# A change to a kernel

A Trainium2 kernel in raw Bass. Each change is traced through the code before it is run; then its result is given, and at the end why.

## The inputs

From the reference program:

~~~python
D_MODEL = 1024
BATCH = 1
SEQ = 512
DEPTH = 1
ROPE_THETA = 500000.0
NORM_EPS = 1e-6
BLOCK_Q = 128
MLA_HEADS = 8
MLA_NOPE_DIM = 64
MLA_ROPE_DIM = 32
MLA_QK_DIM = MLA_NOPE_DIM + MLA_ROPE_DIM
MLA_V_DIM = 64
MLA_Q_RANK = 384
MLA_KV_RANK = 256
MLA_WIDTH = MLA_HEADS * MLA_V_DIM
DIFF_HEADS = 4
DIFF_HEAD_DIM = 64
DIFF_V_DIM = 2 * DIFF_HEAD_DIM
DIFF_ROT_DIM = DIFF_HEAD_DIM // 4
DIFF_QK_WIDTH = DIFF_HEADS * 2 * DIFF_HEAD_DIM
DIFF_WIDTH = DIFF_HEADS * DIFF_V_DIM
N_BRANCHES = 2
IN_SIZES = (MLA_Q_RANK, MLA_KV_RANK, MLA_ROPE_DIM, DIFF_QK_WIDTH, DIFF_QK_WIDTH, DIFF_WIDTH, N_BRANCHES * D_MODEL)
IN_WIDTH = MLA_Q_RANK + MLA_KV_RANK + MLA_ROPE_DIM + 2 * DIFF_QK_WIDTH + DIFF_WIDTH + N_BRANCHES * D_MODEL
FFN_HIDDEN = ((-(-8 * D_MODEL // 3) + 255) // 256) * 256
CHUNK = 64
EPS = 1e-6
ATT_HEADS = 16
ATT_KV_HEADS = 2
HEAD_DIM = 64
ATT_GROUP = ATT_HEADS // ATT_KV_HEADS
ATT_WIDTH = ATT_HEADS * HEAD_DIM
KV_WIDTH = ATT_KV_HEADS * HEAD_DIM
def setup_inputs(seed=0):
    out = dict(first_inputs(seed))
    for name, value in second_inputs(seed + 1).items():
        if name != "x":
            out[name + "_2"] = value
    return out
def setup_inputs(seed=0):
    import zlib
    import numpy as np
    out = dict(_drawn_inputs(seed))
    spreads = {}
    factors = {'norm_mix_g': 3.063,
     'b_gate': 3.195,
     'mla_q_norm_g': 8.0,
     'mla_kv_norm_g': 8.0,
     'diff_lambda_k1': 8.0,
     'diff_lambda_q2': 8.0,
     'diff_subln_g': 6.647,
     'norm_ffn_g': 3.972,
     'norm_final_g': 2.842,
     'norm_g_2': 3.021,
     'b_merge_2': 24.562,
     'att_sinks_2': 64.0,
     'sg_b_2': 2.905,
     'sg_ln_g_2': 8.0,
     'sg_ln_b_2': 29.666}
    for name, (base, spread) in spreads.items():
        noise = np.random.default_rng([zlib.crc32(name.encode()), seed]).standard_normal(out[name].shape)
        drawn = base * np.exp(spread * noise) if base else spread * noise
        out[name] = __import__('jax').numpy.asarray(drawn.astype(out[name].dtype))
    for name, factor in factors.items():
        out[name] = (out[name] * factor).astype(out[name].dtype)
    return out
~~~

## The kernel

This version passes the check below. Parts that the changes do not touch are left out, as marked.

~~~python
import math
from contextlib import ExitStack
import concourse.bass as bass
from concourse import mybir
ALU = mybir.AluOpType
ACT = mybir.ActivationFunctionType
AX = mybir.AxisListType
F32 = mybir.dt.float32
F32R = mybir.dt.float32r
I32 = mybir.dt.int32
P = 128
S = 512
# ... lines 13 to 17 left out
NEG = -1e30
MH, MN, MR, MV = 8, 64, 32, 64
# ... lines 20 to 22 left out
DH, DD, DV = 4, 64, 128
# ... lines 24 to 26 left out
AH, AG, AD = 16, 2, 64
CHUNK = 64
# ... lines 29 to 69 left out
LAG = 3
# ... lines 71 to 91 left out
MLA_STEPS = 4 * MH + LAG
MLA_STREAM = Stream(U0["dk"], [48] * 4, [0, 0, 2] + [(5, 4, 2, 4)[p % 4] for p in range(3, 4 * MH)] + [5] * LAG)
SPLIT_AT = {14: 0, 20: 1, 27: 2, MLA_STEPS: 3}
DIFF_STEPS = 4 * DH + LAG + 4
DIFF_STREAM = Stream(U0["gate_m"] + 1, [24, 48, 24, 48, 24, 48, 24, 48],
                     [2] * 4 * DH + [4] * LAG + [5, 5, 5, 0])
WIN_PIECES = 32
WIN_STEPS = WIN_PIECES + LAG + 2
# ... lines 100 to 111 left out
def build(nc, A):
    with ExitStack() as ctx:
        def sem(name):
            return ctx.enter_context(nc.semaphore(name))
        def sems(names):
            return [sem(n) for n in names.split()]
        def keep(name, shape, dt=F32):
            return ctx.enter_context(nc.sbuf_tensor(name, shape, dt))
        def overlay(*tensors):
            with ExitStack() as sub:
                return [sub.enter_context(nc.sbuf_tensor(n, s, d)) for n, s, d in tensors]
# ... lines 123 to 128 left out
        ident_r = keep("ident_r", [P, P], F32R)
        causal_r = keep("causal_r", [P, P], F32R)
        window_r = keep("window_r", [P, 2, 2 * P], F32R)
        col, hcol = keep("col", [P, 64]), keep("hcol", [P, 64])
        assert NCOLS <= 64
        small = keep("small", [P, 384])
# ... lines 135 to 159 left out
        with ExitStack() as b2:
            def b2keep(name, shape, dt=F32):
                return b2.enter_context(nc.sbuf_tensor(name, shape, dt))
            def b2share(*tensors):
                with ExitStack() as sub:
                    return [sub.enter_context(nc.sbuf_tensor(n, s, d)) for n, s, d in tensors]
# ... lines 166 to 168 left out
            q_split, k_hi, k_lo, v2, prob2, pt2, a_tok = b2share(
                ("q_split", [P, AH, S], F32R), ("k_hi", [P, AG, S], F32R), ("k_lo", [P, AG, S], F32R),
                ("v2", [P, TT, P], F32), ("prob2", [P, 4, S], F32), ("pt2", [P, 2, S], F32), ("a_tok", [P, 2, S], F32))
# ... lines 172 to 180 left out
        ps_s = ctx.enter_context(nc.psum_tensor("ps_s", [P, 2, S], F32))
        ps_t = ctx.enter_context(nc.psum_tensor("ps_t", [P, S], F32))
        ps_o = ctx.enter_context(nc.psum_tensor("ps_o", [P, S], F32))
        def gain(row, k):
            return gain2[:, k:k + 1] if row == "norm_g_2" else col[:, ROW0[row] + k:ROW0[row] + k + 1]
        def side_bank(k):
            return (ps_s[:, 0, :], ps_s[:, 1, :], ps_t[:, :], ps_o[:, :])[k % 4]
# ... lines 188 to 197 left out
        dsink, esink, den2, rden2 = cut(8), cut(8), cut(8), cut(8)
# ... lines 199 to 217 left out
        dve_chain, act_chain, pool_chain = sems("dve_chain act_chain pool_chain")
# ... lines 219 to 240 left out
        (win_s_full, win_max_made, win_exp_made, win_t_full, win_pt_made, win_pv_done, z_tanh, sink_diff,
         sink_exp, a_kept, a_turned, a_gated, at_hi_made, at_lo_made) = sems(
            "win_s_full win_max_made win_exp_made win_t_full win_pt_made win_pv_done z_tanh sink_diff sink_exp "
            "a_kept a_turned a_gated at_hi_made at_lo_made")
# ... lines 245 to 310 left out
        def _(sp):
# ... lines 312 to 335 left out
            sp.dma_start(pos_i[:, :], A["positions"].broadcast_to([P, S])).then_inc(pos_landed, 16)
            straight(1)
            for i, name in enumerate(("diff_lambda_q1", "diff_lambda_k1", "diff_lambda_q2", "diff_lambda_k2")):
                sp.dma_start(lamv[:, i, :], A[name].broadcast_to([P, DD])).then_inc(lam_landed, 16)
            sp.dma_start(sinkb, A["att_sinks_2"].broadcast_to([P, AH])).then_inc(sink_landed, 16)
# ... lines 341 to 368 left out
            sp.dma_start(gf_b[:, :], A["norm_final_g"].rearrange("(a d) -> a d", a=1).broadcast_to([P, D])
# ... lines 370 to 372 left out
            for u in range(U0["q2"], NU):
                if u == U0["za"] + 1:
                    sp.dma_start(wg_in[:, :, :], A["sg_w_2"].rearrange("a g i j -> i (a g) j")).then_inc(wg_landed, 16)
                if u == U0["u2"] + 2:
                    sp.wait_ge(win_pv_done, WIN_PIECES)
                    sp.wait_ge(a_turned, 8)
                    sp.dma_start(sgb_b[:, :, :].rearrange("p g i -> p (g i)"),
                                 A["sg_b_2"].rearrange("a g i -> a (g i)").broadcast_to([P, D])
                                 ).then_inc(sgb_landed, 16)
                    sp.dma_start(lng_b[:, :], A["sg_ln_g_2"].broadcast_to([P, D])).then_inc(ln_landed, 16)
                    sp.dma_start(lnb_b[:, :], A["sg_ln_b_2"].broadcast_to([P, D])).then_inc(ln_landed, 16)
                if u == U0["wo"]:
                    sp.wait_ge(vs_normed, TT)
                    sp.dma_start(lng_b[:, :], A["final_g_2"].rearrange("(a d) -> a d", a=1).broadcast_to([P, D])
# ... lines 387 to 399 left out
        def _(pool):
# ... lines 401 to 408 left out
            pool.affine_select(out=tmp[:, 0, 0:P], in_=tmp[:, 0, 0:P], compare_op=ALU.is_ge, fill=NEG, base=0,
                               pattern=[[-1, P]], channel_multiplier=1).then_inc(consts_made, 1)
            wv = tmp[:, 1, :].rearrange("p (e n) -> p e n", e=2)
            for e in range(2):
                pool.wait_ge(consts_made, 2 * e + 1)
                pool.memset(wv[CHUNK:P, e, 0:CHUNK], NEG).then_inc(consts_made, 1)
                pool.wait_ge(consts_made, 2 * e + 2)
                pool.memset(wv[0:CHUNK, e, 2 * P - CHUNK:2 * P], NEG).then_inc(consts_made, 1)
# ... lines 417 to 453 left out
        def _(act):
# ... lines 455 to 506 left out
            def diff_q_hi(hd):
                act.wait_ge(d_roped, DH + hd + 1)
                for e in range(2):
                    rr = slice(e * DD, e * DD + DD)
# ... lines 511 to 537 left out
            for k in range(1, 4):
                cc = slice(512 * k, 512 * k + 512)
# ... lines 540 to 600 left out
            NP = 4 * MH
            for p in range(MLA_STEPS + 3):
                if p > LAG and (p - LAG - 1) % 4 == 3 and p - LAG - 1 < NP:
                    h = (p - LAG - 1) // 4
                    rr = slice((h % 2) * MV, (h % 2) * MV + MV)
                    act.wait_ge(pv_done, p - LAG)
                    nc.scalar.activation(om_hi[rr, h // 2, :], ps_o[rr, :], ACT.Copy).then_inc(o_hi_made, 1)
                if LAG <= p < NP + LAG:
                    q = p - LAG
# ... lines 610 to 614 left out
                if p < NP:
# ... lines 616 to 619 left out
                    nc.scalar.activation(prob[:, p % 4, 0:n], ps_s[:, p % 2, 0:n], ACT.Exp,
# ... lines 621 to 638 left out
            NP = 4 * DH
            for p in range(DIFF_STEPS + 1):
                hd, r = (p - LAG - 4) // 4, (p - LAG - 4) % 4
                if 0 <= hd < DH and r == 0:
# ... lines 643 to 646 left out
                    for t in range(TT):
                        c = 4 * (hd % 2) + t
                        nc.scalar.activation(o_sb[:, t * P:(t + 1) * P], ps_o[:, t * P:(t + 1) * P], ACT.Copy,
# ... lines 650 to 655 left out
                if LAG <= p < NP + LAG:
                    q = p - LAG
# ... lines 658 to 662 left out
                if p < NP:
                    n = P * (p % 4 + 1)
                    for e, out in enumerate((prob[:, p % 4, 0:n], p2[:, p % 2, 0:n])):
# ... lines 666 to 672 left out
                        nc.scalar.activation(out, ps_s[:, e, 0:n], ACT.Exp, bias=nmax[:, b:b + 1],
# ... lines 674 to 769 left out
            for i in range(4):
                if i:
                    hi(uq2 + i + 2)
                for m in range(2):
                    n = 2 * i + m
                    act.wait_ge(q2_roped, n + 1)
                    for e in range(2):
                        rr = slice(e * AD, e * AD + AD)
# ... lines 778 to 787 left out
            for g in range(AG):
                for e in range(2):
                    nc.scalar.activation(k_hi[e * AD:e * AD + AD, g, :], kv[g * AD:g * AD + AD, 1, :], ACT.Copy
# ... lines 791 to 797 left out
            NP = WIN_PIECES
            for p in range(WIN_STEPS + 1):
                if LAG <= p < NP + LAG:
                    q = p - LAG
                    act.wait_ge(win_t_full, q + 1)
                    if q >= 2:
                        act.wait_ge(win_pv_done, q - 1)
# ... lines 805 to 810 left out
                if p < NP:
                    b = p // 8
                    act.wait_ge(win_max_made, p + 1)
                    if p >= 4:
                        act.wait_ge(win_t_full, p - 3)
                    for e in range(2):
                        j0 = 0 if b else P
                        j = 16 * (b % 2) + window_head(p % 8, e)
                        nc.scalar.activation(prob2[:, p % 4, e * 256 + j0:e * 256 + 256],
                                             ps_s[:, p % 2, e * 256 + j0:e * 256 + 256], ACT.Exp,
                                             bias=nm2[:, j:j + 1], accum_out=rs2[:, j:j + 1]
                                             ).then_inc(win_exp_made, 1)
                if p >= 1 and (p - 1) % 4 == 3 and p - 1 < NP:
# ... lines 824 to 891 left out
        def _(dve):
            V = nc.vector
            chain = [0]
            def link(ins):
                chain[0] += 1
                ins.then_inc(dve_chain, 1)
                return chain[0]
            def after(n):
                dve.wait_ge(dve_chain, n)
# ... lines 901 to 964 left out
            link(V.tensor_copy(ident_r[:, :], ident[:, :]))
            dve.wait_ge(consts_made, 5)
            link(V.tensor_copy(causal_r[:, :], tmp[:, 0, 0:P]))
            after(link(V.tensor_copy(window_r[:, :, :], tmp[:, 1, :].rearrange("p (e n) -> p e n", e=2))))
# ... lines 969 to 974 left out
            for t in range(TT):
# ... lines 976 to 981 left out
                tb = slice(t * P, (t + 1) * P)
# ... lines 983 to 985 left out
            for k in range(1, 4):
                dve.wait_ge(norm_hi, k + 1)
                cc = slice(512 * k, 512 * k + 512)
# ... lines 989 to 1033 left out
            V.tensor_copy(xr_b[:, :], ps_o[:, :]).then_inc(xr_spread, 1)
            after(link(V.tensor_copy(col[:, 8:NCOLS], ps_s[:, 0, 8:NCOLS])))
            link(V.tensor_tensor(gain2, col[:, ROW0["norm_g_2"]:ROW0["norm_g_2"] + KD], ps_s[:, 0, NCOLS:NROWS], ALU.mult))
# ... lines 1037 to 1063 left out
            rr = slice(MN, MQ)
# ... lines 1065 to 1117 left out
            def diff_q_lo(hd):
                for e in range(2):
                    rr, other = slice(e * DD, e * DD + DD), slice((1 - e) * DD, (1 - e) * DD + DD)
# ... lines 1121 to 1127 left out
            NP = 4 * MH
            for p in range(MLA_STEPS + 3):
                if p < NP:
# ... lines 1131 to 1135 left out
                    V.tensor_reduce(nmax[:, b:b + 1], ps_s[:, p % 2, 0:n], AX.X, ALU.max, negate=True
                                    ).then_inc(max_made, 1)
                if p > LAG and (p - LAG - 1) % 4 == 3 and p - LAG - 1 < NP:
                    h = (p - LAG - 1) // 4
                    rr = slice((h % 2) * MV, (h % 2) * MV + MV)
                    dve.wait_ge(o_hi_made, h + 1)
                    V.tensor_tensor(om_lo[rr, h // 2, :], ps_o[rr, :], om_hi[rr, h // 2, :].bitcast(F32), ALU.subtract
                                    ).then_inc(o_free, 1)
                if 1 <= p <= NP:
# ... lines 1145 to 1183 left out
            NP = 4 * DH
            for p in range(DIFF_STEPS + 1):
                hd, r = (p - LAG - 4) // 4, (p - LAG - 4) % 4
# ... lines 1187 to 1192 left out
                if p < NP:
                    n = P * (p % 4 + 1)
                    for e in range(2):
# ... lines 1196 to 1199 left out
                        V.tensor_reduce(nmax[:, b:b + 1], ps_s[:, e, 0:n], AX.X, ALU.max, negate=True
                                        ).then_inc(diff_max_made, 1)
                if 1 <= p <= NP:
# ... lines 1203 to 1285 left out
            after(link(V.tensor_copy(xr_b[:, :], ps_o[:, :])))
# ... lines 1287 to 1316 left out
            def down_rows(n):
                for t in range(TT):
                    u, cc = ud + 6 * n + 5, slice(512 * n, 512 * n + 512)
# ... lines 1320 to 1334 left out
                        norm_lo_chunk("norm_g_2", 2 * KD, k)
            for k in range(4, KD):
                norm_lo_chunk("norm_g_2", 2 * KD, k)
            lo(U0["q2"] + 1)
            dve.wait_ge(down_squared, 16)
            add_parts(2)
            after(link(V.tensor_scalar(var[:, 0:4], ssq[:, 0:4], 1.0 / D, EPS, ALU.mult, ALU.add)))
            after(link(V.tensor_scalar(var[:, 4:8], var[:, 0:4], EPS, None, ALU.mult)))
            after(link(V.scalar_tensor_tensor(out=var[:, 4:8], in0=ssq[:, 4:8], scalar=1.0 / D, in1=var[:, 4:8],
                                              op0=ALU.mult, op1=ALU.add)))
            rsqrt_of(8, made=3)
            lo(U0["q2"] + 2)
            dve.wait_ge(xr_turned, 3)
            after(link(V.tensor_copy(xr_b[:, :], ps_o[:, :])))
            dve.wait_ge(sincos_made, 3)
            for i in range(2):
                link(V.tensor_tensor(rope2[:, i, :], rope2[:, i, :], xr_b[:, :], ALU.mult))
            after(chain[0])
            def q_rests(n):
                for e in range(2):
                    rr, other = slice(e * AD, e * AD + AD), slice((1 - e) * AD, (1 - e) * AD + AD)
                    dve.wait_ge(q2_hi_made, 2 * n + e + 1)
                    V.tensor_tensor(q_split[other, 2 * n + e, :], prob2[rr, n % 2, :],
                                    q_split[rr, 2 * n + e, :].bitcast(F32), ALU.subtract).then_inc(q2_lo_made, 1)
            dve.wait_ge(norm_turned, 3 * KD)
            for i in range(4):
                u = U0["q2"] + i
                if i:
                    lo(u + 2)
                for m in range(2):
                    n = 2 * i + m
                    if n >= 2:
                        dve.wait_ge(q2_lo_made, 2 * (n - 1))
                    rope_bank(u, m, prob2[:, m, :], rope2, swap8, AD ** -0.5, q2_roped, n + 1)
                    if n:
                        q_rests(n - 1)
            u = U0["kv2"]
            rope_bank(u, 0, kv[:, 1, :], rope2, swap8, 1.0, k_roped, 1)
            q_rests(7)
            def normed(dst, u, m):
                V.tensor_tensor(dst, bank(u, m), xr_b[:, :], ALU.mult).then_inc(bank_free, 1)
            normed(kv[:, 0, :], u, 1)
            def z_bank(m, n):
                dve.wait_ge(z_tanh, n + 1)
                V.scalar_tensor_tensor(out=gu[:, n, :], in0=tmp[:, m, :], scalar=1.0, in1=gu[:, n, :], op0=ALU.add,
                                       op1=ALU.mult).then_inc(z_gated, 1)
            for i in range(4):
                u = U0["za"] + i
                lo(u + 1)
                if i == 0:
                    dve.wait_ge(v_turned, 1)
                    V.tensor_copy(v2[:, :, :], ps_t[:, :].rearrange("p (t n) -> p t n", t=TT)).then_inc(v2_made, 1)
                    for g in range(AG):
                        dve.wait_ge(k_hi_made, 2 * g + 2)
                        for e in range(2):
                            V.tensor_tensor(k_lo[e * AD:e * AD + AD, g, :], kv[g * AD:g * AD + AD, 1, :],
                                            k_hi[g * AD:g * AD + AD, g, :].bitcast(F32), ALU.subtract
                                            ).then_inc(k_lo_made, 1)
                V.scalar_tensor_tensor(out=res[:, i, :], in0=res[:, i, :], scalar=rstd[:, i:i + 1], in1=gf_b[:, :],
                                       op0=ALU.mult, op1=ALU.mult).then_inc(x3_made, 1)
                for m in range(2):
                    normed(gz[:, 2 * i + m, :], u, m)
                if i == 3:
                    dve.wait_ge(x3_made, TT)
                    for hb in range(2):
                        dve.wait_ge(wg_turned, hb + 1)
                        link(V.tensor_copy(wg_t[:, 4 * hb:4 * hb + 4, :],
                                           (ps_t, ps_o)[hb][:, :].rearrange("p (g n) -> p g n", g=4)))
                    after(chain[0])
                    V.memset(wg_t[CHUNK:P, :, 0:CHUNK], 0.0).then_inc(wg_made, 1)
            NP = WIN_PIECES
            dve.wait_ge(sink_landed, 16)
            after(link(V.tensor_scalar(nsinkb, sinkb, -1.0, None, ALU.mult)))
            for p in range(WIN_STEPS + 2):
                if p >= LAG + 2 and (p - LAG - 2) % 4 == 3 and p - LAG - 2 < NP:
                    g8 = (p - LAG - 2) // 4
                    b, c0 = g8 // 2, 4 * (g8 % 2)
                    dve.wait_ge(a_turned, g8 + 1)
                    if g8 == 0:
                        dve.wait_ge(za_made, KD)
# ... lines 1415 to 1420 stand in the diff
                    j = 16 * (b % 2) + h
# ... lines 1422 to 1427 stand in the diff
                if p >= 1 and (p - 1) % 4 == 3 and p - 1 < NP:
                    g8 = (p - 1) // 4
                    jj = 16 * (g8 // 2 % 2) + 8 * (g8 % 2)
                    if g8:
                        dve.wait_ge(sink_exp, g8)
                    V.tensor_tensor(dsink, sinkb[:, 8 * (g8 % 2):8 * (g8 % 2) + 8], nm2[:, jj:jj + 8], ALU.add
                                    ).then_inc(sink_diff, 1)
                if p >= LAG and (p - LAG) % 4 == 3 and p - LAG < NP:
                    g8 = (p - LAG) // 4
                    jj = 16 * (g8 // 2 % 2) + 8 * (g8 % 2)
# ... lines 1438 to 1449 stand in the diff
                    normed(gu[:, 2 * (u - U0["zs"]) + m, :], u, m)
                for h in range(2):
                    for u in WIN_STREAM.started(p - 3 - h):
                        lo_half(u + 1, h)
            for i in range(4):
                u = U0["u2"] + i
                lo(u + 1)
                for m in range(2):
                    dve.wait_ge(z_gated, KD) if i == 0 else dve.wait_ge(u_gated, 2 * i + m - 1)
                    normed(tmp[:, m, :], u, m)
                for m in range(2):
                    c = 2 * i + m
                    dve.wait_ge(gelu_made, c + 1)
                    V.scalar_tensor_tensor(out=gu[:, c, :], in0=tmp[:, m, :], scalar=0.5, in1=gu[:, c, :],
                                           op0=ALU.mult, op1=ALU.mult).then_inc(u_gated, 1)
                for c in (2 * i, 2 * i + 1):
                    dve.wait_ge(at_hi_made, c + 1)
                    V.tensor_tensor(at_lo[:, c, :], gz[:, c, :], at_hi[:, c, :].bitcast(F32), ALU.subtract
                                    ).then_inc(at_lo_made, 1)
            for i in range(4):
                u = U0["vs"] + i
                lo(u + 1)
                for t in range(TT if i % 2 else 0):
                    n = 4 * (i // 2) + t
                    dve.wait_ge(gelu_made, 8 + n + 1)
                    V.tensor_reduce(vsum[:, n:n + 1], vs[:, t, 512 * (i // 2):512 * (i // 2) + 512], AX.X, ALU.add
                                    ).then_inc(bank_free, 1)
            dve.wait_ge(bank_free, freed(U0["ga"] - 1, 3))
            after(link(V.tensor_reduce(mean, vsum[:, 0:8].rearrange("p (i t) -> p t i", i=2), AX.X, ALU.add)))
            after(link(V.tensor_scalar(mean, mean, 1.0 / D, None, ALU.mult)))
            V.tensor_scalar(nmean, mean, -1.0, None, ALU.mult).then_inc(vs_summed, 1)
            lo(U0["ga"] + 1)
            def layer_norm(t):
                c0 = link(V.tensor_scalar(vs[:, t, :], vs[:, t, :], mean[:, t:t + 1], rstd[:, t:t + 1], ALU.subtract,
                                          ALU.mult))
                after(c0)
                after(link(V.tensor_tensor(vs[:, t, :], vs[:, t, :], lng_b[:, :], ALU.mult)))
                V.tensor_tensor(vs[:, t, :], vs[:, t, :], lnb_b[:, :], ALU.add).then_inc(vs_normed, 1)
            dve.wait_ge(vs_squared, TT)
            rsqrt(TT, 1.0 / D)
            dve.wait_ge(ln_landed, 32)
            for i in range(4):
                u = U0["ga"] + i
                if i:
                    lo(u + 1)
                layer_norm(i)
                dve.wait_ge(at_lo_made, KD)
                for m in range(2):
                    normed(gz[:, 2 * i + m, :], u, m)
            for i in range(4):
                u = U0["att"] + i
                lo(u + 1)
                for m in range(2):
                    c = 2 * i + m
                    dve.wait_ge(sig_made, c + 1)
                    V.tensor_tensor(gz[:, c, :], bank(u, m), gz[:, c, :], ALU.mult).then_inc(bank_free, 1)
            dve.wait_ge(sgb_landed, 16)
            for g in range(8):
                if g % 2 == 0:
                    lo(U0["gs"] + g // 2 + 1)
                dve.wait_ge(mix_full, g + 1)
                tb = tmp[:, g % 2, :]
                if g >= 2:
                    dve.wait_ge(sg_lo_made, g - 1)
                after(link(V.tensor_tensor(tb.rearrange("p (b n) -> p b n", b=TT),
                                           side_bank(g).rearrange("p (b n) -> p b n", b=TT),
                                           sgb_b[:, g:g + 1, :].broadcast_to([P, TT, P]), ALU.add)))
                V.tensor_tensor(tb, tb, gu[:, g, :], ALU.mult).then_inc(mix_gated, 1)
                dve.wait_ge(sg_hi_made, g + 1)
                V.tensor_tensor(at_lo[:, g, :], tb, at_hi[:, g, :].bitcast(F32), ALU.subtract).then_inc(sg_lo_made, 1)
                normed(gu[:, g, :], U0["gs"] + g // 2, g % 2)
            for i in range(4):
                u = U0["sgo"] + i
                lo(u + 1)
                for m in range(2):
                    c = 2 * i + m
                    dve.wait_ge(sig_made, KD + c + 1)
                    V.tensor_tensor(gu[:, c, :], bank(u, m), gu[:, c, :], ALU.mult).then_inc(bank_free, 1)
                    dve.wait_ge(bank_free, freed(u, m))
                    V.tensor_tensor(gu[:, c, :], gu[:, c, :], gz[:, c, :], ALU.add).then_inc(y_sum, 1)
# ... lines 1530 to 1532 left out
            for i in range(4):
# ... lines 1534 to 1538 left out
                for t in range(TT if i % 2 else 0):
                    cc = slice(512 * (i // 2), 512 * (i // 2) + 512)
# ... lines 1541 to 1547 left out
        def _(pe):
            T = nc.tensor
# ... lines 1550 to 1556 left out
            def unit(u, s, bank_slot, due, kind, k, w, acts, a=0, b=None, chunk_waits=None, w_by_chunk=False,
# ... lines 1558 to 1570 left out
                for i, n in enumerate(order):
# ... lines 1572 to 1582 left out
                    if kind == "F":
                        ins = T.matmul(ps_mm[:, 2 * bank_slot + m, :], wt[:, kk, m * P:(m + 1) * P],
                                       acts[ap][:, kk, :], start=(r == 0), stop=(r == per - 1),
                                       skip_group_check=chunk_waits is not None)
                    else:
                        tt, r2 = r // (3 * k), r % (3 * k)
                        t = 2 * m + tt
                        ins = T.matmul(ps_mm[:, 2 * bank_slot + m, tt * w:(tt + 1) * w],
# ... lines 1591 to 1596 left out
            def wide_unit(u, acts, chunk_waits=None, w_by_chunk=False, token_done=None):
# ... lines 1598 to 1609 left out
                for t, kk in order:
# ... lines 1611 to 1615 left out
                    for n, (wp, ap) in enumerate(PASSES):
                        ins = T.matmul(ps_mm[:, (2 * (g % 2) + t) % 4, :], acts[ap][:, k0 + kk, t * P:(t + 1) * P],
# ... lines 1618 to 1634 left out
            def keep_warm(n):
                for _ in range(n):
                    T.matmul(ps_o[:, :], ident_r[:, :], window_r[:, :, :].rearrange("p e n -> p (e n)"),
                             start=True, stop=True)
            def turn_chunks(src, n, base):
                for t in range(TT):
                    for done, count in scaled_when(t, n, norm_scaled, norm_scaled_act):
                        pe.wait_ge(done, count)
                    for k in range(4):
                        ins = T.transpose(side_bank(k)[:, t * P:(t + 1) * P], src[:, t, k * P:(k + 1) * P],
# ... lines 1645 to 1647 left out
                for k in range(4, KD):
                    pe.wait_ge(norm_lo, base + k - 3)
                    for t in range(TT):
                        ins = T.transpose(side_bank(k)[:, t * P:(t + 1) * P], src[:, t, k * P:(k + 1) * P], ident[:, :])
# ... lines 1652 to 1655 left out
            T.transpose(ps_mm[:, 3, 0:8], rows[0:8, :], ident[0:8, 0:8]).then_inc(cols_turned, 1)
            def turn_x(t, k):
                out = side_bank(k)[:, t * P:(t + 1) * P] if k else ps_mm[:, t, 0:P]
                return T.transpose(out, x_in[:, t, k * P:(k + 1) * P], ident[:, :])
            def first_products(t, kk):
                for n, (wp, ap) in enumerate(PASSES):
                    ins = T.matmul(ps_mm[:, t, :], acts_x[ap][:, kk, t * P:(t + 1) * P],
# ... lines 1663 to 1688 left out
            T.transpose(ps_s[:, 0, 0:NROWS], rows[0:NROWS, :], ident[0:NROWS, 0:NROWS])
            pe.wait_ge(rstd_made, 1)
            for t in range(TT):
                ins = T.transpose(ps_o[:, t * P:(t + 1) * P], rstd[:, 12 + t:13 + t].broadcast_to([P, P]), ident[:, :])
            ins.then_inc(xr_turned, 1)
            straight(2, "T", acts_x)
            wide_unit(U0["dv"], acts_x)
            pe.wait_ge(lat_scaled, 2 * TT)
            for i in range(6):
                if i >= 4:
                    pe.wait_ge(lat_lo, i - 3)
                for t in range(TT):
                    if i < 5:
                        ins = T.transpose(side_bank(i)[:, t * P:(t + 1) * P], lat[:, t, i * P:(i + 1) * P], ident[:, :])
                    else:
                        ins = T.transpose(side_bank(i)[0:MQ, t * P:(t + 1) * P], lat[:, t, LAT - MQ:LAT], ident[:, :])
# ... lines 1705 to 1716 left out
            NP = 4 * MH
            for p in range(MLA_STEPS):
                if p < NP:
# ... lines 1720 to 1725 left out
                    sb_ = ps_s[:, p % 2, :]
                    T.matmul(sb_[:, 0:n], qm[0:MQ, h, t * P:(t + 1) * P], km[0:MQ, h, 0:n], start=True, stop=False)
                    T.matmul(sb_[:, n - P:n], ident_r[:, :], causal_r[:, :], start=False, stop=True
                             ).then_inc(s_full, 1)
                q = p - LAG
                if q >= 0:
# ... lines 1732 to 1735 left out
                    for j in range(t + 1):
                        ins = T.transpose(ps_t[:, j * P:(j + 1) * P], prob[:, q % 4, j * P:(j + 1) * P], ident[:, :])
                    ins.then_inc(t_full, 1)
                stream(MLA_STREAM, p, lambda u: acts_x)
                if q >= 0:
# ... lines 1741 to 1746 left out
                    hh = slice((h // 2) * 2 * MV, (h // 2 + 1) * 2 * MV)
                    for j in range(t + 1):
                        ins = T.matmul(ps_o[:, t * P:(t + 1) * P], vm[:, j, hh],
# ... lines 1750 to 1755 left out
            NP = 4 * DH
            for p in range(DIFF_STEPS):
                if p < NP:
                    h, t = p // 4, p % 4
                    n = P * (t + 1)
                    for e in range(2):
# ... lines 1762 to 1766 left out
                        for k in (kd_hi, kd_lo):
                            T.matmul(ps_s[:, e, 0:n], qd[:, 2 * h + e, t * P:(t + 1) * P], k[:, 2 * h + e, 0:n],
                                     start=(k is kd_hi), stop=False)
                        T.matmul(ps_s[:, e, n - P:n], ident_r[:, :], causal_r[:, :], start=False, stop=True
                                 ).then_inc(diff_s_full, 1)
                q = p - LAG
                turned = 7 <= q < NP and (q - 7) % 4 == 0
# ... lines 1774 to 1776 left out
                if 0 <= q < NP:
# ... lines 1778 to 1783 left out
                    for j in range(t + 1):
                        ins = T.transpose(ps_t[:, j * P:(j + 1) * P], prob[:, q % 4, j * P:(j + 1) * P], ident[:, :])
                    ins.then_inc(diff_t_full, 1)
                stream(DIFF_STREAM, p, streamed, (0.5, 1) if turned else (0, 1))
                if 0 <= q < NP:
# ... lines 1789 to 1792 left out
                    for j in range(t + 1):
                        ins = T.matmul(ps_o[:, t * P:(t + 1) * P], pt[:, q % 2, j * P:(j + 1) * P],
                                       dv[:, j, h * DV:(h + 1) * DV], start=(j == 0), stop=(j == t))
                    ins.then_inc(diff_pv_done, 1)
                if q >= 6 and (q - 6) % 4 == 0:
                    hd = (q - 6) // 4
                    pe.wait_ge(o_scaled, 4 * hd + 4)
                    pe.wait_ge(diff_pt_made, min(q + 1, NP))
                    for t in range(TT):
                        ins = T.transpose(ps_t[:, t * P:(t + 1) * P], o_sb[:, t * P:(t + 1) * P], ident[:, :])
# ... lines 1803 to 1809 left out
            def turn_token(u, t, ks):
                pe.wait_ge(bank_free, freed(u, t))
                for k in ks:
                    if t == 0 and k >= 4:
                        pe.wait_ge(norm_lo, KD + k - 3)
                    ins = T.transpose(side_bank(k)[:, t * P:(t + 1) * P], res[:, t, k * P:(k + 1) * P], ident[:, :])
# ... lines 1816 to 1821 left out
            def turn_last(t):
                if t:
                    turn_token(U0["out"] + 3, t - 1, range(4, KD))
            for i in range(4):
                if i < 2:
                    pe.wait_ge(merged_lo, 4 * (i + 1))
                wide_unit(U0["out"] + i, (mg_hi, mg_lo), token_done=(None, None, turn_first, turn_last)[i])
            uf = U0["ffn"]
            gf = group_of(uf)
            def turn_rest(kk):
                if kk == 2:
                    turn_token(U0["out"] + 3, 3, range(4, KD))
            unit(uf, uf % 2, gf % 2, lambda m: bank_due(gf, m), "F", 8, 256, acts_x, chunk_waits=(norm_lo, KD),
                 begin_chunk=turn_rest)
            pe.wait_ge(rstd_made, 2)
            for t in range(TT):
                ins = T.transpose(ps_o[:, t * P:(t + 1) * P], rstd[:, t:t + 1].broadcast_to([P, P]), ident[:, :])
            ins.then_inc(xr_turned, 1)
            unit(uf + 1, (uf + 1) % 2, (gf + 1) % 2, lambda m: bank_due(gf + 1, m), "F", 8, 256, acts_x)
            with pe.Fori(1, KF // 2) as j:
                for h in range(2):
                    def due(m):
                        pe.wait_ge(bank_free, j * 4 + (freed(uf + h, m) - 4))
                    unit(j * 2 + (uf + h), (uf + h) % 2, (gf + h) % 2, due, "F", 8, 256, acts_x)
            def turn_y(n, t, ks):
                pe.wait_ge(bank_free, freed(U0["down"] + 6 * n + 5, t))
                for k in ks:
                    if t == 0 and k >= 4:
                        pe.wait_ge(norm_lo, 2 * KD + k - 3)
                    ins = T.transpose(side_bank(k)[:, t * P:(t + 1) * P], res[:, t, k * P:(k + 1) * P], ident[:, :])
                    if t == TT - 1:
                        ins.then_inc(norm_turned, 1)
            def turn_y_first(t):
                if t == 1:
                    for tt in range(TT):
                        turn_y(0, tt, range(4))
            def turn_y_last(t):
                if t:
                    turn_y(1, t - 1, range(4, KD))
            for i in range(12):
                if i < 6:
                    pe.wait_ge(h_lo_made, sum(DOWN_K[0][:i + 1]))
                wide_unit(U0["down"] + i, (h_hi, h_lo), token_done={8: turn_y_first, 11: turn_y_last}.get(i))
            def turn_y_rest(kk):
                if kk == 2:
                    turn_y(1, 3, range(4, KD))
            uq2 = U0["q2"]
            unit(uq2, uq2 % 2, group_of(uq2) % 2, lambda m: bank_due(group_of(uq2), m), "F", 8, 256, acts_x,
                 chunk_waits=(norm_lo, 2 * KD), begin_chunk=turn_y_rest)
            straight(uq2 + 1, "F", acts_x, 0, 12)
            pe.wait_ge(rstd_made, 3)
            for t in range(TT):
                ins = T.transpose(ps_o[:, t * P:(t + 1) * P], rstd[:, 4 + t:5 + t].broadcast_to([P, P]), ident[:, :])
            ins.then_inc(xr_turned, 1)
            straight(uq2 + 1, "F", acts_x, 12, 48)
            for i in (2, 3):
                straight(uq2 + i, "F", acts_x)
            straight(U0["kv2"], "F", acts_x)
            straight(U0["za"], "F", acts_x)
            pe.wait_ge(bank_free, freed(U0["kv2"], 1))
            for t in range(TT):
                ins = T.transpose(ps_t[:, t * P:(t + 1) * P], kv[:, 0, t * P:(t + 1) * P], ident[:, :])
            ins.then_inc(v_turned, 1)
            for i in range(1, 4):
                straight(U0["za"] + i, "F", acts_x)
                if i == 3:
                    pe.wait_ge(wg_landed, 16)
                    pe.wait_ge(v2_made, 1)
                    for hb in range(2):
                        for g in range(4):
                            ins = T.transpose((ps_t, ps_o)[hb][:, g * P:(g + 1) * P], wg_in[:, 4 * hb + g, :],
                                              ident[:, :])
                        ins.then_inc(wg_turned, 1)
            pe.wait_ge(k_lo_made, 4)
            pe.wait_ge(q2_lo_made, AH)
            NP = WIN_PIECES
            for p in range(WIN_STEPS):
                if p < NP:
                    b, i = p // 8, p % 8
                    if p >= 2:
# ... lines 1902 to 1918 stand in the diff
                    if q == 0:
                        pe.wait_ge(wg_made, 1)
                    pe.wait_ge(win_exp_made, 2 * (q + 1))
                    if q >= 1:
                        pe.wait_ge(win_pt_made, q)
                    if q >= 5 and (q - 5) % 4 == 0:
                        pe.wait_ge(a_gated, (q - 5) // 4 + 1)
                    for e in range(2):
                        for kb in range(0 if q // 8 else 1, 2):
                            c = (2 * e + kb) * P
                            ins = T.transpose(ps_t[:, c:c + P], prob2[:, q % 4, c:c + P], ident[:, :])
                    ins.then_inc(win_t_full, 1)
                stream(WIN_STREAM, p, lambda u: acts_x)
                if q >= 4 and q % 4 == 0:
                    g8 = (q - 4) // 4
                    pe.wait_ge(a_kept, g8 + 1)
                    pe.wait_ge(win_pt_made, min(q + 1, NP))
                    for c in range(4):
                        ins = T.transpose(ps_t[:, c * P:(c + 1) * P], a_tok[:, g8 % 2, c * P:(c + 1) * P], ident[:, :])
                    ins.then_inc(a_turned, 1)
                if 0 <= q < NP:
                    b, i = q // 8, q % 8
                    pe.wait_ge(win_pt_made, q + 1)
                    if q % 4 == 0 and q:
                        pe.wait_ge(a_kept, q // 4)
                    for e in range(2):
                        o = window_head(i % 4, e) * AD
                        for kb in range(0 if b else 1, 2):
                            c = (2 * e + kb) * P
                            ins = T.matmul(ps_o[:, o:o + AD], pt2[:, q % 2, c:c + P],
                                           v2[:, b - 1 + kb, (i // 4) * AD:(i // 4 + 1) * AD],
                                           start=(kb == (0 if b else 1)), stop=(kb == 1))
                    ins.then_inc(win_pv_done, 1)
            for i in range(4):
                straight(U0["u2"] + i, "F", acts_x)
            for i in range(4):
                wide_unit(U0["vs"] + i, acts_x)
            for i in range(4):
                straight(U0["ga"] + i, "F", acts_x)
            pe.wait_ge(at_lo_made, KD)
            for i in range(4):
                straight(U0["att"] + i, "F", (at_hi, at_lo))
            pe.wait_ge(vs_normed, TT)
            for g in range(8):
                if g >= 4:
                    pe.wait_ge(sg_lo_made, g - 3)
                for b in range(TT):
                    ins = T.matmul(side_bank(g)[:, b * P:(b + 1) * P], vs[:, b, g * P:(g + 1) * P], wg_t[:, g, :],
                                   start=True, stop=True)
                ins.then_inc(mix_full, 1)
                straight(U0["gs"] + g // 2, "F", acts_x, 24 * (g % 2), 24 * (g % 2) + 24)
            pe.wait_ge(sg_lo_made, 8)
            for i in range(4):
                straight(U0["sgo"] + i, "F", (at_hi, at_lo))
            for i in range(4):
                if i < 2:
                    pe.wait_ge(y_lo_made, 4 * (i + 1))
                wide_unit(U0["wo"] + i, acts_x)
_INS = ["x", "positions", "norm_mix_g", "w_in", "b_gate", "mla_q_norm_g", "mla_w_uq", "mla_kv_norm_g", "mla_w_ukv",
        "diff_lambda_q1", "diff_lambda_k1", "diff_lambda_q2", "diff_lambda_k2", "diff_subln_g", "w_branch_mla",
        "w_branch_diff", "w_out", "norm_ffn_g", "w_ffn_gate", "w_ffn_up", "w_ffn_down", "norm_final_g", "norm_g_2",
        "w_in_2", "b_merge_2", "att_sinks_2", "sg_w_2", "sg_b_2", "sg_ln_g_2", "sg_ln_b_2", "w_att_out_2",
        "w_sg_out_2", "w_o_2", "final_g_2"]
def rope_frequencies():
    import numpy as np
    f = np.zeros((P, 2), np.float32)
    theta = np.float64(500000.0)
    for i in range(MR // 2):
        w = np.float32(theta ** (-2.0 * i / MR))
        for r in range(0, P, MR):
            f[r + i, 0], f[r + MR // 2 + i, 0] = -w, w
    rot = DD // 4
    for i in range(rot // 2):
        w = np.float32(theta ** (-2.0 * i / rot))
        for r in (0, DD):
            f[r + i, 1], f[r + rot // 2 + i, 1] = -w, w
    return f
def kernel(**inputs):
    import numpy as np
    import concourse.bacc as bacc
# ... lines 1999 to 2011 left out
~~~

## The check

Each version is built for the chip and then run in the instruction-level simulator with its race detector on. The run must end, and the outputs must be finite and agree with the reference within bounds. A version can fail by a data race, a semaphore race, a deadlock, NaN or inf, wrong values, a read of memory that it has not written, or a refusal by the build. The simulator fills memory that was never written with NaN and refuses most reads of bytes that still belong to an earlier tile.

## Change 1, to the kernel above

~~~diff
--- before.py
+++ after.py
@@ -1415,6 +1415,12 @@
                     g = gz[:, c0:c0 + 4, b * P:b * P + P]
                     V.tensor_tensor(g, ps_t[:, :].rearrange("p (c n) -> p c n", c=4), g, ALU.mult
                                     ).then_inc(a_gated, 1)
+                if p >= LAG + 1 and (p - LAG - 1) % 4 == 3 and p - LAG - 1 < NP:
+                    g8 = (p - LAG - 1) // 4
+                    dve.wait_ge(win_pv_done, 4 * g8 + 4)
+                    V.tensor_tensor(a_tok[:, g8 % 2, :].rearrange("p (h n) -> p h n", h=8),
+                                    ps_o[:, :].rearrange("p (h n) -> p h n", h=8),
+                                    rden2.unsqueeze(2).broadcast_to([P, 8, AD]), ALU.mult).then_inc(a_kept, 1)
                 if p < NP:
                     b, i = p // 8, p % 8
                     h = window_head(i, 0)
@@ -1422,6 +1428,11 @@
                     j0 = 0 if b else P
                     dve.wait_ge(win_s_full, p + 1)
                     mx = nmax[:, 2 * (p % 4):2 * (p % 4) + 2]
+                    sc = ps_s[:, p % 2, :].rearrange("p (e n) -> p e n", e=2)
+                    outside = link(V.memset(sc[0:CHUNK, :, 2 * P - CHUNK:2 * P], NEG))
+                    if b:
+                        outside = link(V.memset(sc[CHUNK:P, :, 0:CHUNK], NEG))
+                    after(outside)
                     after(link(V.tensor_reduce(mx, ps_s[:, p % 2, :].rearrange("p (e n) -> p e n", e=2)[:, :, j0:256],
                                                AX.X, ALU.max, negate=True)))
                     V.tensor_tensor(nm2[:, j:j + 3:2], mx, nsinkb[:, h:h + 3:2], ALU.min).then_inc(win_max_made, 1)
@@ -1438,12 +1449,6 @@
                     dve.wait_ge(sink_exp, g8 + 1)
                     after(link(V.tensor_tensor(den2, rs2[:, jj:jj + 8], esink, ALU.add)))
                     after(link(V.reciprocal(rden2, den2)))
-                if p >= LAG + 1 and (p - LAG - 1) % 4 == 3 and p - LAG - 1 < NP:
-                    g8 = (p - LAG - 1) // 4
-                    dve.wait_ge(win_pv_done, 4 * g8 + 4)
-                    V.tensor_tensor(a_tok[:, g8 % 2, :].rearrange("p (h n) -> p h n", h=8),
-                                    ps_o[:, :].rearrange("p (h n) -> p h n", h=8),
-                                    rden2.unsqueeze(2).broadcast_to([P, 8, AD]), ALU.mult).then_inc(a_kept, 1)
                 for u, m in WIN_STREAM.banks.get(p - 1, ()):
                     z_bank(m, 2 * (u - U0["zs"]) + m)
                 for u, m in WIN_STREAM.banks.get(p, ()):
@@ -1902,17 +1907,13 @@
                         pe.wait_ge(win_exp_made, 2 * (p - 1))
                     j0 = 0 if b else P
                     k0 = (b - 1) * P if b else 0
-                    ends = slice(0, 4, 3) if b else slice(3, 4)
-                    T.matmul(ps_s[:, p % 2, :].rearrange("p (e c n) -> p e c n", e=2, c=4)[:, :, ends, :],
-                             ident_r[:, :], window_r[:, :, :].rearrange("p e (c n) -> p e c n", c=4)[:, :, ends, :],
-                             start=True, stop=False, skip_group_check=True)
                     for e in range(2):
                         h = window_head(i, e)
                         out = ps_s[:, p % 2, e * 256 + j0:e * 256 + 256]
                         T.matmul(out, q_split[:, h, b * P:(b + 1) * P], k_hi[:, i // 4, k0:(b + 1) * P],
-                                 start=False, stop=False, skip_group_check=True)
+                                 start=True, stop=False)
                         ins = T.matmul(out, q_split[:, h, b * P:(b + 1) * P], k_lo[:, i // 4, k0:(b + 1) * P],
-                                       start=False, stop=(e == 1), skip_group_check=True)
+                                       start=False, stop=True)
                     ins.then_inc(win_s_full, 1)
                 q = p - LAG
                 if 0 <= q < NP:
~~~

### Trace

1. The diff, hunk by hunk.
 - DVE window loop, near the top of the body: the block that writes `a_tok[:, g8 % 2, :]` from `ps_o` and `rden2`, waits `win_pv_done` and increments `a_kept`, is inserted here.
 - DVE, inside `if p < NP`: one or two memsets of `NEG` into `ps_s[:, p % 2, :]`, each linked on `dve_chain`, then `after(outside)`.
 - DVE, after the reciprocal: the old place of the `a_tok` block is removed.
 - PE, scores: the mask matmul from `ident_r` and `window_r` is removed. The `k_hi` matmul now has `start=True`, `k_lo` has `stop=True` for both e, and the `skip_group_check` arguments are gone.

2. When does the moved block run relative to its `rden2`? With `LAG = 3` the reciprocal runs at p = 6, 10, ..., 34, and the `a_tok` block at p = 7, 11, ..., 35. So `after(link(V.reciprocal(rden2, den2)))` is a full iteration earlier, and its chain wait completes the write. The next reciprocal, at p = 10, is further away from the read at p = 7 than before; the `after` waits of trips 8 and 9 and the `after` on `den2` at p = 10 stand between them on the same queue, which the Trainium skill calls strict FIFO for VectorE. The value used is the one for its own g8.

3. Can the moved wait form a cycle? At p = 7 DVE now waits `win_pv_done >= 4` before the max of piece 7. The increment for q = 3 is issued at PE trip 6, behind scores 6 (needs `win_exp_made >= 10`, pieces 0 to 4), the turn of q = 3 (needs 8) and `win_pt_made >= 4`. ACT copies q = 3 in its trip 6, ahead of its exp of piece 6. None of these needs the max of piece 7. The old order had DVE wait `win_s_full >= 8` first, which PE issues in trip 7, after that PV. The new wait is therefore met before the one that formerly preceded it.

4. Other DVE work that changed sides of the block: the sink difference runs at p = 4, 8, ... and the denominator at p = 6, 10, ...; the moved block runs only at p % 4 == 3. Of the named blocks, only the max block is passed. `z_bank`, `normed` and `lo_half` still follow it as before, so PE's `stream` and ACT's z work gain no new dependency on it. A middle trip, p = 19: g8 = 3, wait 16, PV of q = 15 from PE trip 18. Last, p = 35: g8 = 7, wait 32, PE trip 34, inside `WIN_STEPS = 37`; DVE runs 39 trips. No cycle.

5. Are `a_tok` and `ps_o` still protected? Slot g8 % 2 was last read by the turn of g8 - 2. DVE waits `a_turned >= g8` at p = 4*g8 + 4, in the gate block for g8 - 1, before the write at p = 4*g8 + 7. For g8 = 2: waited at p = 12, written at p = 15. PE overwrites `ps_o` at q = 4 only after `a_kept >= 1`, and reads `a_tok` after `a_kept >= g8 + 1`. At p = 7 the `ps_o` read waits for all four PV pieces. The earlier position only releases PE sooner.

6. Do the memsets reproduce the mask? Pool wrote `wv[CHUNK:P, e, 0:CHUNK]` and `wv[0:CHUNK, e, 2 * P - CHUNK:2 * P]` with NEG. The new code writes rows 0:64, columns 192:256 of each e, and for b > 0 rows 64:128, columns 0:64. The removed matmul added chunks 0 and 3 for b > 0 and only chunk 3 for b = 0, the same two quadrilaterals. Does overwrite instead of add matter? A modest score added to -1e30 is lost in fp32, and the exponential is zero either way. The other halves of the old chunks got whatever base `window_r` holds; its initial fill is among the left-out lines, but as a mask with only these NEG fills the printed roles are consistent with zero. Bounds: p = 0 has b = 0, j0 = 128; the memset columns 192:256 and 448:512 lie in the written ranges 128:256 and 384:512. p = 8 has j0 = 0 and all 512 columns are written.

7. Are the PSUM flags right? Each `ps_s[:, p % 2, :]` is 512 fp32, one 2 KiB bank. For e = 0, `k_hi` starts, `k_lo` accumulates on the bits just set. Then e = 1 starts and, by the Trainium skill's PSUM page, clears bits over the whole bank but not data. Does that spoil e = 0? Its group has already issued both matmuls, and nothing accumulates there again. e = 1's `k_lo` finds its own bits set by its `k_hi`. The two groups are sequential, with stop before the next start, so dropping `skip_group_check` meets no open group. At the next use of the bank, p + 2, `start=True` overwrites the NEG left by DVE.

8. Is the memset legal? It is a VectorE write of fp32 into PSUM, which the same page permits, at start partitions 0 and 64, with free strides [256, 2] and [1, 64]. It has no SBUF inputs, so the two-quadrant hang has no candidate here.

9. Is it ordered against PE? `dve.wait_ge(win_s_full, p + 1)` precedes it, and that increment sits on the last matmul; matmuls complete in program order. At p = 0 the first accessor of the bank is still PE, at the same position as the removed mask matmul, under the same preceding waits. PE's scores p + 1 target the other bank. Scores p + 2 wait `win_exp_made >= 2*(p + 1)`, meaning both exps of piece p.

10. Is it ordered against the reduce and ACT? The two memsets take chain values c + 1 and c + 2; `outside` becomes c + 2, and `after(c + 2)` needs both increments. For b = 0 it is c + 1. Their rows are disjoint. The reduce starts afterwards, is itself waited for, and then `nm2` increments `win_max_made`. ACT's exp waits for `win_max_made >= p + 1`, so it sees the NEG values. While DVE touches bank p % 2, ACT may be in exp p - 1 on the other bank; exp p - 2 on this bank is done because scores p waited for it. No bank conflict follows.

11. Does the longer `dve_chain` disturb other counts? There are 32 + 24 = 56 more increments, all counted by `chain[0]` in `link`; every printed later wait uses returned values or `chain[0]`. `window_r` is still written by DVE and used by `keep_warm`. Nothing lost its producer.

12. Weighing. The riskiest access is DVE writing NEG into a score bank between PE's writes and ACT's read. It closes with `dve.wait_ge(win_s_full, p + 1)` ahead, `after(outside)` behind, and `win_max_made` to ACT. The moved wait closes by PE issuing PV q = 3 before scores 7. The remaining uncertainty is in left-out lines, such as the base of `window_r`. The forecast is that the version runs to the end with matching values.

Verdict before the run: it passes the check (chance of passing: 93 in 100).

### Result

The version failed with a data race.

~~~text
RaceCondition: Single-core race (core 0)
READ(small) without proper synchronization with prior op WRITE(small) which is DVE instruction #898, but this READ is only synchronized with DVE instructions through #897.
Prior Instruction I-3773 : DVE TensorTensor wait:S[dve_chain]>=277 out=[dt.float32@small_set+186:[[384, 128], [2, 2]]] in=[dt.float32@small_set+102:[[384, 128], [1, 2]], dt.float32@small_set+154:[[384, 128], [2, 2]]] op=AluOpType.min  update:S[win_max_made]++1
Current Instruction I-3779 : DVE TensorTensor wait:S[sink_exp]>=7 out=[dt.float32@small_set+221:[[384, 128], [1, 8]]] in=[dt.float32@small_set+133:[[384, 128], [1, 8]], dt.float32@small_set+181:[[384, 128], [1, 8]]] op=AluOpType.add  update:S[sink_diff]++1
~~~

## Trying a fix

The write is the min of piece p = 31 into `nm2`, columns 29 and 31, which increments `win_max_made`. The read is the `dsink` add at p = 32: g8 = 7, `sink_exp` >= 7, `nm2` from column 24. It is ordered only through #897, one short of #898. At p = 4, 8, ..., 28 the next piece's max block waits `dve_chain` between the two; at p = 32, `if p < NP` skips that block. Before the change, the `a_tok` write for g8 = 6 followed the min of piece 31. PE's turn waits `a_kept` >= 7, so the gate's `a_turned` >= 7 at p = 32 covered that min. Hoisting the block removed this cover. The `dsink` read needs its own completion wait; placing it there keeps the hoist. The printed `rden2` and `den2` accesses keep their waits.

~~~diff
--- before.py
+++ after.py
@@ -1442,4 +1442,5 @@
                     if g8:
                         dve.wait_ge(sink_exp, g8)
+                    dve.wait_ge(win_max_made, min(p + 1, NP))
                     V.tensor_tensor(dsink, sinkb[:, 8 * (g8 % 2):8 * (g8 % 2) + 8], nm2[:, jj:jj + 8], ALU.add
                                     ).then_inc(sink_diff, 1)
~~~

At p = 32 the wait asks for 32, so all mins have finished before `dsink` reads `nm2`. In earlier trips it asks for p + 1, exactly the mins DVE has issued by then, so no increment is left uncounted and none depends on later work: no deadlock. No storage or chain count changes. The remaining risk is another order that the old position of `a_tok` supplied, or a mask detail in left-out lines; both look small. Chance of passing: 89 in 100.

The patched version passed the check.

The pass confirms that the missing order was the min of piece 31 before the `dsink` read, with the hoisted `a_tok` block and the memset mask both kept; the patched version was not run on a chip. The patch cures the fault but orders more than needed: in the seven trips p = 4 to 28 the `dve_chain` waits already covered the read, and there DVE also waits for the min of piece p, which `dsink` does not read. The printed lines show no second place to mend.

## Why change 1 failed

The rule is that a DVE read of what an earlier DVE instruction wrote needs a wait that reaches that write, direct or through another engine, or an explicit drain between the two. `sink_exp >= 7` reaches back only to the difference at p = 28. In the passing kernel the loop DVE to `a_kept` to PE to `a_turned` supplied the rest.

The Trainium skill's VectorE page says the DRAIN after every DVE op does not make a same-engine read-after-write safe, but that one intervening DVE op removed the stale read it measured. The `a_gated` multiply at p = 32 intervenes here, so harm on a chip is unlikely.

The trace in hindsight. Step 4 stopped short. Its "Of the named blocks, only the max block is passed" is true, but the step checked only what the moved block might delay, not what its increment had vouched for by standing after the max block. It listed the sink difference at p = 4, 8, ... and never carried that list to p = 32, the one such trip with no max block. There the gate wait is `a_turned >= g8 + 1` with g8 = 6, and following it back through `a_kept` lands on the moved line at p = 31.

Step 5's "The earlier position only releases PE sooner" is false for the same reason, since `a_turned` then says less about DVE's own past. Step 11's "Nothing lost its producer" is true of counts but missed a lost order. The memset and PSUM reasoning of steps 7 to 10 is consistent with the patched version passing with those lines.

To carry over. When a block with a semaphore increment moves ahead of another access on its engine, follow that increment through the other engines back to each later wait, and check which later reads or writes relied on it, above all in the first trip after a guarded block stops running.
